# A change to a kernel

A Trainium2 kernel in Tile for eight cores. Each change is traced through the code before it is run; then its result is given, and at the end why.

## The inputs

From the reference program:

~~~python
D_MODEL = 1024
BATCH = 1
SEQ = 512
DEPTH = 1
CONV_A_CH = 512
CONV_A_WIDTH = 31
CONV_A_LN_EPS = 1e-5
RWKV_HEADS = 8
RWKV_HEAD = 64
RWKV_DIM = RWKV_HEADS * RWKV_HEAD
LORA_W = 64
LORA_A = 64
LORA_G = 128
RWKV_GN_EPS = 64e-5
LRU_DIM = 1024
LRU_HEADS = 8
LRU_BLOCK = LRU_DIM // LRU_HEADS
LRU_CONV = 4
LRU_C = 8.0
N_EXPERTS = 64
TOP_K = 8
N_GROUPS = 8
TOPK_GROUPS = 4
EXPERT_FF = 256
SHARED_FF = 256
ROUTED_SCALE = 2.5
MOE_BLOCK = 128
NORM_EPS = 1e-6
N_BRANCH = 3
N_MOD = 6
COLS_A = 2 * CONV_A_CH
COLS_B = 3 * RWKV_DIM + LORA_W + LORA_A + LORA_G
COLS_C = 2 * LRU_DIM
COLS_G = N_BRANCH * D_MODEL
IN_COLS = COLS_A + COLS_B + COLS_C + COLS_G
MIX_SPLITS = (COLS_A, COLS_A + COLS_B, COLS_A + COLS_B + COLS_C)
RWKV_SPLITS = (RWKV_DIM, 2 * RWKV_DIM, 3 * RWKV_DIM, 3 * RWKV_DIM + LORA_W,
               3 * RWKV_DIM + LORA_W + LORA_A)
kernel_name = 'adaln_hybrid_conv_rwkv7_rglru_moe'
~~~

## The kernel

This version passes the check below. Parts that the changes do not touch are left out, as marked.

~~~python
import numpy as np
import ml_dtypes
import concourse.bass as bass
# ... lines 4 to 9 stand in the diff
CORES = ("core_a", "core_b", "hbm")
GROUPS = [list(range(8))]
DBG = None
# ... lines 13 to 27 left out
def kernel(tc, ins, outs):
    nc = tc.nc
    PE, DVE, ACT, POOL, SP = nc.tensor, nc.vector, nc.scalar, nc.gpsimd, nc.sync
    pid = SP.partition_id()
# ... lines 32 to 52 left out
    cst_d = nc.inline_tensor(packs, name="cst_pack")
    oneh = np.zeros((8, 8, 128), np.float32)
    for e in range(8):
        oneh[e, e, :] = 1.0
    oneh_d = nc.inline_tensor(oneh.astype(ml_dtypes.bfloat16), name="cst_oneh")
    selm = np.zeros((128, 4, 64), np.float32)
    for t in range(4):
# ... lines 60 to 65 stand in the diff
    es = contextlib.ExitStack()
# ... lines 67 to 76 stand in the diff
                tag = ("r", "in")[cyc[0] % 2] if cyc[0] % 5 < 4 else "r"
                cyc[0] += 1
            pool = psM_[0] if tag == "ps" else psA
            return pool.tile(list(shape), dt, tag=tag, name="psb", bufs=NB[tag])
        psM_ = [None]
# ... lines 82 to 88 stand in the diff
            return ap.unsqueeze(1).to_broadcast([ap.shape[0], 4, ap.shape[1]])
        m_hl = keep.tile([128, 2, 512], BF16, name="m_hl")
        mod2 = keep.tile([128, 256], F32, name="mod2")
        xown = keep.tile([128, 512], BF16, name="xown")
        sA = keep.tile([128, 512], BF16, name="sA")
        sB = keep.tile([128, 512], BF16, name="sB")
        sC = keep.tile([128, 512], BF16, name="sC")
        gates = keep.tile([128, 3, 512], F32, name="gates")
        onesf = keep.tile([128, 128], F32, name="onesf")
        POOL.memset(onesf[:], 1.0)
        ones = onesf[:]
# ... lines 100 to 107 left out
        P1 = p1.enter_context(tc.sbuf_pool(name="p1", bufs=1))
        dgp = p1.enter_context(tc.sbuf_pool(name="dgp", bufs=2))
# ... lines 110 to 130 stand in the diff
        POOL.memset(rst[:].rearrange("p (i t) -> p i t", t=64)[:, :, 0:1], 0.0)
        nxt = [0]
        def addcol(parts, eng=SP):
            j = nxt[0]
            nxt[0] += 1
            for base, ap in parts:
                n = ap.shape[0]
                eng.dma_start(out=colb[base:base + n, j:j + 1], in_=ap.rearrange("(p o) -> p o", o=1))
            return j
        def cast(a, b):
            DVE.tensor_copy(out=colf[:, a:b], in_=colb[:, a:b])
        def one(k, eng=SP, base=0):
            return addcol([(base, ins[k][0])], eng)
        wq = ins["w_in"][0]
        def ldw(dst0, off, n):
# ... lines 146 to 182 stand in the diff
        SP.dma_start(out=gnb_[:, 0, :], in_=ins["gn_b_g"][0].partition_broadcast(128))
        SP.dma_start(out=gnb_[:, 1, :], in_=ins["gn_b_b"][0].partition_broadcast(128))
        c_cab, c_lag, c_lab = (addcol([(0, ins[k][0]), (64, ins[k][0])]) for k in ("conv_a_b", "ln_a_g", "ln_a_b"))
# ... lines 186 to 188 left out
        assert nxt[0] <= NC, nxt[0]
        SP.dma_start(out=colb[:, c_cw:c_cw + 4], in_=ins["conv_c_w"][0].rearrange("m c -> c m"))
        SP.dma_start(out=lwa[:, 0, :], in_=ins["lru_wa"][0, 0])
        SP.dma_start(out=lwa[:, 1, :], in_=ins["lru_wx"][0, 0])
# ... lines 193 to 197 left out
        SP.dma_start(out=oneh_s[:], in_=oneh_d[:, :, :])
        SP.dma_start(out=lowm_s[:], in_=lowm_d[:, :, :])
        SP.dma_start(out=rw[:], in_=ins["router_w"][0].rearrange("(p c) n -> p c n", c=8))
        SP.dma_start(out=shw[:, :, 0:32], in_=ins["sh_w1"][0].rearrange("(p c) n -> p c n", c=8))
        SP.dma_start(out=shw[:, :, 32:64], in_=ins["sh_w3"][0].rearrange("(p c) n -> p c n", c=8))
        SP.dma_start(out=shw2[:], in_=ins["sh_w2"][0])
        for j in range(2):
# ... lines 205 to 211 stand in the diff
        ACT.activation(cs[:], ccol[:], AF.Tanh, scale=0.5)
        DVE.scalar_tensor_tensor(cs[:], cs[:], 1.0, ccol[:], OP.add, OP.mult)
# ... lines 214 to 221 stand in the diff
        mod1 = P0.tile([128, 2], F32, name="mod1")
        DVE.tensor_reduce(mod1[:], pm[:, 0:4].rearrange("p (b h) -> p b h", h=2), AX.X, OP.add)
        DVE.tensor_tensor(mod1[:], mod1[:], adab1[:], OP.add)
        modg = P0.tile([128, 8, 2], F32, name="modg")
        def gather(dst, src, pattern="R p f -> S p R f", kind="repeat"):
            with tc.collective(replica_groups=GROUPS, shared_outs=[dst], sems=1) as cc:
                inc = cc.remote_dma_broadcast_einops(dst, src, remote_sem=cc.sems[0], **{kind: pattern})
                cc.wait_inc(cc.sems[0], inc, acquire=[dst])
# ... lines 230 to 267 stand in the diff
        ACT.activation(S(0), lam, AF.Abs)
        ACT.activation(S(1), S(0), AF.Exp, scale=-1.0)
        DVE.tensor_scalar(S(2), S(1), 1.0, None, OP.add)
        ACT.activation(S(3), S(2), AF.Ln)
        DVE.tensor_scalar(S(4), S(2), -1.0, None, OP.add)
        DVE.tensor_scalar(S(5), S(4), 0.0, None, OP.is_equal)
        DVE.tensor_scalar(S(4), S(4), 1e-30, None, OP.max)
        DVE.reciprocal(S(4), S(4))
        DVE.scalar_tensor_tensor(S(3), S(3), S(4), S(5), OP.mult, OP.add)
        DVE.tensor_tensor(S(3), S(3), S(1), OP.mult)
        DVE.tensor_scalar(S(6), lam, -1.0, 0.0, OP.mult, OP.max)
# ... lines 279 to 308 stand in the diff
                try:
                    next(g)
                except StopIteration as e:
                    return e.value
        def wt(shape=(128, 512), dt=F32, tag="wt"):
            nbuf = 2 if tag in ("evac", "pp", "shd", "th", "fe") else 1
            return W1.tile(list(shape), dt, tag=tag, name=tag, bufs=nbuf)
# ... lines 316 to 324 left out
        def split(hi, lo, src):
            ACT.copy(hi, src)
            DVE.tensor_tensor(lo, src, hi, OP.subtract)
        def colsum(srcs):
            pc_ = bank()
            for si, s_ in enumerate(srcs):
                for i in range(4):
# ... lines 332 to 395 stand in the diff
                hh_ = slice(64 * h, 64 * h + 64)
                for si, s_ in enumerate((uc, uq)):
                    for i in range(2):
                        PE.matmul(st_ps[h][:, 2 * si + i:2 * si + i + 1], s_[hh_, 128 * i:128 * i + 128], ones[hh_, 0:1], start=True, stop=True)
                DVE.tensor_copy(out=stl[:].rearrange("p (s i) -> p s i", s=2)[:, :, 2 * h:2 * h + 2], in_=st_ps[h][:, 0:4].rearrange("p (s i) -> p s i", s=2))
            stg = P1.tile([128, 8, 8], F32, name="stg")
            gather(stg[:], stl[:])
# ... lines 403 to 419 left out
            ACT.activation(tla[:], ga[:], AF.Tanh, scale=la)
            ACT.activation(aa[:], ga[:], AF.Exp, scale=la)
            a2 = wt(tag="evac")
            POOL.tensor_tensor(a2[:], aa[:], aa[:], OP.mult)
            DVE.scalar_tensor_tensor(a2[:], a2[:], 1.0, tla[:], OP.add, OP.mult)
            ACT.activation(a2[:], a2[:], AF.Sqrt, scale=-1.0)
            POOL.tensor_tensor(gx[:], gx[:], xc[:], OP.mult)
# ... lines 427 to 433 stand in the diff
            POOL.tensor_tensor(yg[:], yg[:], tg[:], OP.mult)
            ACT.activation(yg[:], yg[:], AF.Tanh, scale=0.7978845608028654)
# ... lines 436 to 453 stand in the diff
            lh = P1.tile([128, 2, 256], BF16, name="lh")
            split(lh[:, 0, :], lh[:, 1, :], ln[:])
            for h in range(2):
                for l in range(2):
                    (ACT.copy if l else DVE.tensor_copy)(sA[64 * l:64 * l + 64, 256 * h:256 * h + 256], lh[64 * h:64 * h + 64, l, :])
            yield
            yield "tail"
            pm2 = fb((128, 256))
            cb2 = wt((128, 8, 2, 64), BF16, tag="sgc")
            DVE.tensor_copy(out=cb2[:], in_=chl[:].unsqueeze(3).to_broadcast([128, 8, 2, 64]))
            for c in range(8):
                if c % 2 == 1:
                    yield
                for h in range(2):
                    for j in range(2):
# ... lines 469 to 475 stand in the diff
                held[0] = next(sg_, "end")
                n -= 1
        def through(m):
            while held[0] != m and held[0] != "end":
                held[0] = next(sg_, "end")
            held[0] = next(sg_, "end")
# ... lines 482 to 493 stand in the diff
        def mix(out, pp, d, a, b, cmu):
            DVE.scalar_tensor_tensor(out, d[a:b, :], colf[a:b, cmu:cmu + 1], pp[a:b, 1:513], OP.mult, OP.add)
        rT = P1.tile([64, 512], F32, name="rT")
        kT = P1.tile([64, 512], F32, tag="q9", name="kT")
        KpV = P1.tile([128, 512], F32, tag="q11", name="KpV")
# ... lines 499 to 504 stand in the diff
        kx = P1.tile([64, 512], F32, tag="q8", name="kx")
# ... lines 506 to 538 stand in the diff
        DVE.tensor_scalar(hb0[:, 1:2], C(c_a0), 0.5, None, OP.mult)
        ACT.activation(sg[:], zp[0:64, :], AF.Tanh, bias=hb0[:, 0:1], scale=0.5)
        DVE.tensor_scalar(sg[:], sg[:], 0.5, 0.5, OP.mult, OP.add)
# ... lines 542 to 547 stand in the diff
        Pd = P1.tile([64, 512], F32, tag="q15", name="Pd")
        Pi = P1.tile([64, 512], F32, tag="q6", name="Pi")
        Pv = P1.tile([64, 512], F32, tag="q7", name="Pv")
        cm = wt(tag="sq")
        POOL.tensor_tensor(cm[0:64, :], cum[:], sg[:], OP.subtract)
        ACT.activation(Pd[:], cum[:], AF.Exp, scale=-LW)
        ACT.activation(Pi[:], cum[:], AF.Exp, scale=LW)
# ... lines 555 to 571 left out
        DVE.tensor_copy(out=pcs[:], in_=Pd[:, 63::64])
# ... lines 573 to 580 left out
        XT = [P1.tile([128, 4, 128], F32, tag=("q0", "q2")[i], name="XT%d" % i) for i in range(2)]
        X = [P1.tile([128, 4, 128], F32, tag=("q1", "q3")[i], name="X%d" % i) for i in range(2)]
        bc2 = lambda ap: ap.unsqueeze(1).to_broadcast([128, 2, 128])
        def scores(src, o0, o1):
            for hf in range(2):
                pS = bank((128, 2, 2, 128))
                for i in range(2):
                    q = 2 * hf + i
# ... lines 589 to 597 stand in the diff
        for q in range(4):
            PE.matmul(pM[:, q, :], ART[:, q, 0, :], BT[:, 128 * q:128 * q + 128], start=True, stop=True)
        DVE.tensor_tensor(X[0][:], pM[:], bc4(mN16), OP.mult)
        DVE.tensor_tensor(XT[0][:], MT[:], bc4(mN16T), OP.mult)
        ET = [P1.tile([128, 4, 128], F32, tag=("q4", "q5")[i], name="ET%d" % i) for i in range(2)]
        POOL.tensor_tensor(ET[0][:], MT[:], bc4(mE32T), OP.mult)
# ... lines 604 to 610 stand in the diff
            for q in range(4):
# ... lines 612 to 618 stand in the diff
            PE.transpose(tA[:, 128 * i:128 * i + 128], ABp[:, 128 * i:128 * i + 128], identf)
        for i in range(4):
            PE.transpose(tK[:, 128 * i:128 * i + 128], KpV[:, 128 * i:128 * i + 128], identf)
# ... lines 622 to 625 left out
        ACT.copy(ANV[:, :, 0:64], v4(tA)[:, :, 0:64])
        ACT.copy(Bp_t[:], v4(tA)[:, :, 64:128])
        ACT.copy(KV_t[:], v4(tK))
# ... lines 629 to 635 stand in the diff
                    PE.matmul(pNV[:, q, :], NT[:, q, :], KV_t[:, q, 64:128], start=True, stop=True)
                ACT.copy(ANV[:, :, 64:128], pNV[:])
            n = 1 - cur
            x2 = mm4(XT[cur], X[cur])
            ACT.copy(X[n][:], x2[:])
            if lev < 2:
# ... lines 642 to 664 stand in the diff
        rk_ = wt((64, 512), tag="evac")
        DVE.scalar_tensor_tensor(rk_[:], rT[:], C(c_rk), kh[:], OP.mult, OP.mult)
# ... lines 667 to 669 left out
        DVE.tensor_copy(out=bs[:], in_=pb_[:, 0:4])
# ... lines 671 to 691 stand in the diff
        QT = P1.tile([64, 512], F32, tag="q13", name="QT")
        DVE.tensor_tensor(v4(QT), pQ[:].rearrange("p (i t) -> p i t", i=4), ART[:, :, 1, :], OP.add)
        pG = [bank((64, 4, 64)), bank((64, 4, 64))]
        pH = [bank((64, 4, 64)), bank((64, 4, 64))]
        for q in range(4):
            for h in range(2):
                sl = slice(64 * h, 64 * h + 64)
# ... lines 699 to 704 stand in the diff
        DVE.tensor_tensor(GT[:].rearrange("p q h t -> p (q h) t"), i64.unsqueeze(1).to_broadcast([64, 8, 64]), pcb, OP.mult)
        for h in range(2):
            DVE.tensor_tensor(GT[:, :, h, :], GT[:, :, h, :], pG[h][:], OP.add)
# ... lines 708 to 716 stand in the diff
        for c in range(1, 8):
            if c < 7:
                pS = bank((64, 64))
                PE.matmul(pS[:], GT[:, c // 2, c % 2, :], ST[:, c, :], start=True, stop=True)
# ... lines 721 to 727 stand in the diff
        mv2 = P1.tile([128, 4, 4], F32, name="mv2")
        ACT.copy(Y[:], pY[:])
        DVE.tensor_reduce(mv2[:, 0, :], pY[:], AX.X, OP.add)
        DVE.tensor_scalar(mv2[:, 0, :], mv2[:, 0, :], 1.0 / 64, None, OP.mult)
        DVE.tensor_tensor(Y[:], Y[:], mv2[:, 0, :].unsqueeze(2).to_broadcast([128, 4, 64]), OP.subtract)
        ACT.activation(yq[:], Y[:], AF.Square)
# ... lines 734 to 740 stand in the diff
        DVE.tensor_tensor(Y[:], Y[:], mv2[:, 2, :].unsqueeze(2).to_broadcast([128, 4, 64]), OP.mult)
        DVE.tensor_tensor(Y[:], Y[:], bon[:], OP.add)
        DVE.tensor_tensor(Y[:], Y[:], gg[:], OP.mult)
        pYT = bank((64, 512))
        for q in range(4):
            PE.transpose(pYT[:, 128 * q:128 * q + 128], Y[:, q, :], identf)
# ... lines 747 to 758 left out
        PR = pr.enter_context(tc.sbuf_pool(name="pr", bufs=1, side="right"))
# ... lines 760 to 763 left out
        rA = PR.tile([128, 8, 512], BF16, name="rA")
        rC = PR.tile([128, 8, 512], BF16, name="rC")
        for h in range(2):
            SP.dma_start(out=pjA[64 * h:64 * h + 64, :, :], in_=ins["proj_a"][0].rearrange("(r c) n -> c r n", c=64))
            SP.dma_start(out=pjB[64 * h:64 * h + 64, :, :], in_=ins["proj_b"][0].rearrange("(r c) n -> c r n", c=64))
        SP.dma_start(out=pjC[:], in_=ins["proj_c"][0].rearrange("(r c) n -> c r n", c=128))
        SP.dma_start(out=wout[:], in_=ins["w_out"][0].rearrange("(c p) n -> p c n", p=128))
# ... lines 771 to 788 stand in the diff
            load13(e)
        def project(w, r):
            p = bank()
# ... lines 792 to 889 left out
        DVE.max(out=top[:], in_=mkf)
        rep = P2.tile([64, 64], F32, name="rep")
        DVE.match_replace(out=rep[:], in_to_replace=top[:], in_values=mkf, imm_value=-3e30)
# ... lines 893 to 924 left out
        for e in range(8):
            for f in range(2):
                q1 = bank()
                q3 = bank()
# ... lines 929 to 945 left out
        SP.dma_start(out=selb[:], in_=sel_d[:, :, :])
# ... lines 947 to 972 left out
~~~

## The check

Each version is built for the chip and then run in the instruction-level simulator with its race detector on. The run must end, and the outputs must be finite and agree with the reference within bounds. A version can fail by a data race, a semaphore race, a deadlock, NaN or inf, wrong values, a read of memory that it has not written, or a refusal by the build. The simulator fills memory that was never written with NaN and refuses most reads of bytes that still belong to an earlier tile. Tile gives a tile its slot at its first write; tiles of one tag take their slots in the order in which the code first writes them, while other ready work may be reordered; a deadlock over slots is found when the kernel is built.

## Change 1, to the kernel above

~~~diff
--- before.py
+++ after.py
@@ -4,6 +4,7 @@
 from concourse import mybir
 F32 = mybir.dt.float32
 BF16 = mybir.dt.bfloat16
+F32R = mybir.dt.float32r
 AF = mybir.ActivationFunctionType
 OP = mybir.AluOpType
 AX = mybir.AxisListType
@@ -60,6 +61,10 @@
         for p in range(128):
             selm[p, t, 16 * t + p % 16] = 1.0
     sel_d = nc.inline_tensor(selm.astype(ml_dtypes.bfloat16), name="cst_sel")
+    tscm = np.zeros((128, 1), np.float32)
+    tscm[96:104] = 1.0
+    tscm[104:120] = 0.5
+    tsc_d = nc.inline_tensor(tscm, name="cst_tsc")
     lowm = np.broadcast_to((np.arange(8)[None, :] < np.arange(8)[:, None]).astype(np.float32)[None], (64, 8, 8)).copy()
     lowm_d = nc.inline_tensor(lowm, name="cst_low")
     import contextlib
@@ -67,10 +72,9 @@
     with es:
         keep = es.enter_context(tc.sbuf_pool(name="keep", bufs=1))
         psx = contextlib.ExitStack()
-        psA = psx.enter_context(tc.psum_pool(name="psa", bufs=1))
         mode = ["cyc"]
         cyc = [0]
-        NB = {"r": 3, "in": 2, "f": 2, "ps": 8}
+        NB = {"r": 3, "in": 2, "f": 3, "ps": 8}
         def bank(shape=(128, 512), dt=F32):
             tag = mode[0]
             if tag == "cyc":
@@ -82,7 +86,6 @@
         cst = keep.tile([128, 8, 128], F32, name="cst")
         identf = cst[:, 0, :]
         mU, mUI, mN16, mN16T, mE32T, mE64T, pairm = (cst[:, i, :] for i in range(1, 8))
-        identb = keep.tile([128, 128], BF16, name="identb")
         oneh_s = keep.tile([8, 8, 128], BF16, name="oneh_s")
         lowm_s = keep.tile([64, 8, 8], F32, name="lowm_s")
         def bc4(ap):
@@ -110,21 +113,22 @@
         W1 = p1.enter_context(tc.sbuf_pool(name="w1p", bufs=1))
         p0 = contextlib.ExitStack()
         P0 = p0.enter_context(tc.sbuf_pool(name="p0", bufs=1, side="right"))
-        x_tok = P0.tile([128, 4, 1024], BF16, tag="xx", name="x_tok")
+        x_tok = P0.tile([128, 4, 1024], BF16, tag="x8", name="x_tok")
         ccol = P0.tile([128, 8], BF16, name="ccol")
-        ada1 = P0.tile([128, 8, 256], BF16, name="ada1")
+        ada1 = P0.tile([128, 8, 512], BF16, tag="xl", name="ada1")
         adab1 = P0.tile([128, 2], BF16, name="adab1")
         ada2 = P1.tile([128, 8, 512], BF16, name="ada2")
         adab2 = P1.tile([128, 256], BF16, name="adab2")
-        wi = P0.tile([128, 8, 1216], BF16, name="wi")
+        wi = P0.tile([128, 8, 1024], BF16, name="wi")
         NC = 30
         colb = P1.tile([128, NC], BF16, name="colb")
         colf = P1.tile([128, NC], F32, name="colf")
-        wup = P1.tile([128, 64], BF16, name="wup")
+        wup = P1.tile([64, 2, 64], BF16, name="wup")
         gup = P1.tile([128, 64], BF16, name="gup")
         rst = P1.tile([64, 512], BF16, name="rst")
         wcol = P1.tile([128, 32], BF16, name="wcol")
         lwa = P1.tile([128, 2, 128], BF16, name="lwa")
+        POOL.memset(wi[:, :, 200:224], 0.0)
         POOL.memset(colb[:], 0.0)
         POOL.memset(wcol[:], 0.0)
         POOL.memset(rst[:], 1.0)
@@ -146,37 +150,39 @@
             SP.dma_start(out=wi[:, :, dst0:dst0 + n], in_=wq[:, off if isinstance(off, slice) else bass.ds(off, n)].rearrange("(c p) n -> p c n", p=128))
         mu = ins["mu_b"][0]
         SP.dma_start(out=ccol[:], in_=ins["c"][0, :].rearrange("(c p) -> p c", p=128))
-        SP.dma_start(out=ada1[:], in_=ins["ada_w"][0, :, bass.ds(pid * 256, 256)].rearrange("(c p) n -> p c n", p=128))
+        SP.dma_start(out=ada1[:, :, 0:256], in_=ins["ada_w"][0, :, bass.ds(pid * 256, 256)].rearrange("(c p) n -> p c n", p=128))
         SP.dma_start(out=adab1[:], in_=ins["ada_b"][0, bass.ds(pid * 256, 256)].rearrange("(b p) -> p b", p=128))
         ACT.dma_start(out=x_tok[:, 0:2, :], in_=ins["x"][0, 0:256].rearrange("(i p) d -> p i d", p=128))
-        ACT.dma_start(out=x_tok[:, 2:4, :], in_=ins["x"][0, 256:512].rearrange("(i p) d -> p i d", p=128))
+        SP.dma_start(out=x_tok[:, 2:4, :], in_=ins["x"][0, 256:512].rearrange("(i p) d -> p i d", p=128))
         SP.dma_start(out=cst[:, 0, :], in_=cst_d[:, 0, :])
         SP.dma_start(out=colb[:, 0:8], in_=ins["norm1"][0].rearrange("(c p) -> p c", p=128))
         nxt[0] = 8
         c_lam = one("lru_lambda")
         ldw(0, pid * 64 + 1024, 64)
         ldw(64, pid * 64 + 1536, 64)
-        ldw(128, slice(2560, 2688), 128)
-        ldw(384, pid * 64 + 2048, 64)
-        ldw(256, slice(2688, 2816), 128)
+        ldw(128, pid * 64 + 2048, 64)
+        ldw(192, pid * 8 + 2624, 8)
+        ldw(224, pid * 8 + 2560, 8)
+        ldw(232, pid * 16 + 2688, 16)
         c_w0, c_a0, c_kk, c_ka = (one(k) for k in ("w0", "a0", "k_k", "k_a"))
-        SP.dma_start(out=wup[0:64, :], in_=ins["w_up"][0])
-        SP.dma_start(out=wup[64:128, :], in_=ins["a_up"][0])
+        SP.dma_start(out=wup[:, 0, :], in_=ins["w_up"][0])
+        SP.dma_start(out=wup[:, 1, :], in_=ins["a_up"][0])
         SP.dma_start(out=gup[:], in_=ins["g_up"][0])
         SP.dma_start(out=cst[:, 1:8, :], in_=cst_d[:, 1:8, :])
-        c_mx = addcol([(0, mu[1536:1664])])
         c_mrk = addcol([(0, mu[bass.ds(pid * 64, 64)]), (64, mu[bass.ds(pid * 64 + 512, 64)])])
-        c_mv = addcol([(0, mu[bass.ds(pid * 64 + 1024, 64)])])
-        c_mg = addcol([(0, mu[1664:1792])])
+        c_mv = addcol([(0, mu[bass.ds(pid * 64 + 1024, 64)]), (64, mu[bass.ds(pid * 8 + 1600, 8)]),
+                       (96, mu[bass.ds(pid * 8 + 1536, 8)]), (104, mu[bass.ds(pid * 16 + 1664, 16)])])
+        tsc = P1.tile([128, 1], F32, name="tsc")
+        SP.dma_start(out=tsc[:], in_=tsc_d[:, :])
         c_e1 = nxt[0]
-        ldw(448, pid * 64, 64)
-        ldw(512, pid * 64 + 512, 64)
+        ldw(256, pid * 64, 64)
+        ldw(320, pid * 64 + 512, 64)
+        for b in range(3):
+            ldw(640 + 128 * b, pid * 128 + 4864 + 1024 * b, 128)
+        ldw(384, pid * 128 + 2816, 128)
+        ldw(512, pid * 128 + 3840, 128)
         SP.dma_start(out=wcol[0:64, 0:31], in_=ins["conv_a_w"][0].rearrange("m c -> c m"))
         SP.dma_start(out=wcol[64:128, 0:31], in_=ins["conv_a_w"][0].rearrange("m c -> c m"))
-        for b in range(3):
-            ldw(832 + 128 * b, pid * 128 + 4864 + 1024 * b, 128)
-        ldw(576, pid * 128 + 2816, 128)
-        ldw(704, pid * 128 + 3840, 128)
         c_rk = addcol([(0, ins["r_k"][0, 0])])
         gnb_ = P1.tile([128, 2, 64], BF16, name="gnb_")
         gnr = P1.tile([128, 2, 64], F32, name="gnr")
@@ -205,7 +211,6 @@
             SP.dma_start(out=n2b[64 * j:64 * j + 64, :], in_=ins["norm2"][0, 512 * j:512 * j + 512].partition_broadcast(64))
             SP.dma_start(out=fnb[64 * j:64 * j + 64, :], in_=ins["final_norm"][512 * j:512 * j + 512].partition_broadcast(64))
         SP.dma_start(out=rbias[:], in_=ins["router_bias"][0].partition_broadcast(64))
-        DVE.tensor_copy(out=identb[:], in_=identf)
         C = lambda j, a=0, b=64: colf[a:b, j:j + 1]
         cs = P0.tile([128, 8], F32, name="cs")
         chl = P1.tile([128, 8, 2], BF16, name="chl")
@@ -214,8 +219,8 @@
         DVE.tensor_scalar(cs[:], cs[:], 0.5, None, OP.mult)
         DVE.tensor_copy(out=chl[:, :, 0], in_=cs[:])
         DVE.tensor_tensor(chl[:, :, 1], cs[:], chl[:, :, 0], OP.subtract)
-        mode[0] = "r"
-        pm = bank()
+        psA = psx.enter_context(tc.psum_pool(name="psa", bufs=1))
+        pm = psA.tile([128, 512], F32, tag="f", name="psb", bufs=3)
         for b in range(2):
             for c in range(8):
                 PE.matmul(pm[:, 2 * b:2 * b + 2], ada1[:, c, 128 * b:128 * b + 128], chl[:, c, :], start=c == 0, stop=c == 7)
@@ -230,38 +235,58 @@
         gather(modg[:], mod1[:])
         ssq = P0.tile([128, 4], F32, name="ssq")
         junk = P0.tile([128, 1024], BF16, name="junk")
-        for i in range(4):
-            ACT.activation(junk[:], x_tok[:, i, :], AF.Square, accum_out=ssq[:, i:i + 1])
+        junk2 = P0.tile([128, 1024], BF16, name="junk2")
         chalf = P1.tile([128, 8], F32, name="chalf")
         POOL.memset(chalf[:], -0.5)
         sv = P0.tile([128, 4], F32, name="sv")
-        DVE.tensor_scalar(sv[:], ssq[:], 1.0 / 1024, 1e-6, OP.mult, OP.add)
         sr = P0.tile([128, 4], F32, name="sr")
-        POOL.tensor_tensor(sr[:], sv[:], chalf[:, 0:4], OP.pow)
+        xs = P0.tile([128, 4, 1024], F32, tag="xx", name="xs")
+        for h in range(2):
+            i = 2 * h
+            hs = slice(i, i + 2)
+            ACT.activation(junk[:], x_tok[:, i, :], AF.Square, accum_out=ssq[:, i:i + 1])
+            DVE.scalar_tensor_tensor(junk2[:], x_tok[:, i + 1, :], 1.0, x_tok[:, i + 1, :], OP.mult, OP.mult, accum_out=ssq[:, i + 1:i + 2])
+            DVE.tensor_scalar(sv[:, hs], ssq[:, hs], 1.0 / 1024, 1e-6, OP.mult, OP.add)
+            POOL.tensor_tensor(sr[:, hs], sv[:, hs], chalf[:, hs], OP.pow)
+            ACT.activation(xs[:, i, :], x_tok[:, i, :], AF.Copy, scale=sr[:, i:i + 1])
+            DVE.tensor_scalar(xs[:, i + 1, :], x_tok[:, i + 1, :], sr[:, i + 1:i + 2], None, OP.mult)
         def bcast(cols4, bk=None):
             dg = dgp.tile([128, 4, 128], F32, tag="dg", name="dg")
             DVE.tensor_tensor(dg[:], bc4(identf), cols4.unsqueeze(2).to_broadcast([128, 4, 128]), OP.mult)
             pb = (bk or bank)()
             PE.matmul(pb[:], ones, dg[:].rearrange("p i t -> p (i t)"), start=True, stop=True)
             return pb
-        xT = P0.tile([128, 8, 512], BF16, name="xT")
-        mode[0] = "cyc"
-        for c in range(8):
-            pt = bank((128, 512), BF16)
-            for i in range(4):
-                PE.transpose(pt[:, 128 * i:128 * i + 128], x_tok[:, i, 128 * c:128 * c + 128], identb[:])
-            (ACT.copy if c % 2 else DVE.tensor_copy)(xT[:, c, :], pt[:])
-        mode[0] = "r"
-        s_ps = bcast(sr[:])
-        s_b = P0.tile([128, 512], F32, name="s_b")
-        ACT.copy(s_b[:], s_ps[:])
+        onesr = P1.tile([128, 128], F32R, name="onesr")
+        POOL.tensor_copy(out=onesr[:], in_=ones)
+        def bcast2(cols4):
+            hl_ = P1.tile([128, 2, 4], F32R, tag="hl_", name="hl_")
+            DVE.tensor_copy(out=hl_[:, 0, :], in_=cols4)
+            DVE.tensor_tensor(hl_[:, 1, :], cols4, hl_[:, 0, :], OP.subtract)
+            pb = psA.tile([128, 512], F32, tag="f", name="psb", bufs=NB["f"])
+            for h in range(2):
+                dg = dgp.tile([128, 4, 128], F32R, tag="dg", name="dgr")
+                DVE.tensor_tensor(dg[:], bc4(identf), hl_[:, h, :].unsqueeze(2).to_broadcast([128, 4, 128]), OP.mult)
+                PE.matmul(pb[:], onesr[:], dg[:].rearrange("p i t -> p (i t)"), start=h == 0, stop=h == 1)
+            return pb
+        tags = ("in", "in", "r", "r", "r", "f", "f", "f")
+        pxt = [psA.tile([128, 512], F32, tag=t_, name="psb", bufs=NB[t_]) for t_ in tags]
+        for i in range(4):
+            for c in range(8):
+                PE.transpose(pxt[c][:, 128 * i:128 * i + 128], xs[:, i, 128 * c:128 * c + 128], identf)
         cast(0, 9)
         acol = P0.tile([128, 8], F32, name="acol")
         mgf = modg[:].rearrange("p r b -> p (r b)")
         DVE.scalar_tensor_tensor(acol[:], mgf[:, 8:16], 1.0, colf[:, 0:8], OP.add, OP.mult)
-        shl = P0.tile([128, 8, 2], BF16, name="shl")
-        DVE.tensor_copy(out=shl[:, :, 0], in_=mgf[:, 0:8])
-        DVE.tensor_tensor(shl[:, :, 1], mgf[:, 0:8], shl[:, :, 0], OP.subtract)
+        xh = P0.tile([128, 8, 512], BF16, tag="x8", name="xh")
+        xl = P0.tile([128, 8, 512], BF16, tag="xl", name="xl")
+        hf = P0.tile([128, 8, 512], F32, tag="xx", name="hf")
+        for c in range(8):
+            if c in (1, 3, 4, 5, 7):
+                ACT.activation(hf[:, c, :], pxt[c][:], AF.Identity, bias=mgf[:, c:c + 1], scale=acol[:, c:c + 1])
+            else:
+                DVE.tensor_scalar(hf[:, c, :], pxt[c][:], acol[:, c:c + 1], mgf[:, c:c + 1], OP.mult, OP.add)
+            ACT.copy(xh[:, c, :], hf[:, c, :])
+            (POOL if c in (3, 6) else DVE).tensor_tensor(xl[:, c, :], hf[:, c, :], xh[:, c, :], OP.subtract)
         sp = P1.tile([128, 8], F32, name="sp")
         lam = colf[:, c_lam:c_lam + 1]
         S = lambda i: sp[:, i:i + 1]
@@ -279,30 +304,16 @@
         DVE.tensor_tensor(S(3), S(3), S(6), OP.add)
         DVE.tensor_scalar(S(3), S(3), -8.0, None, OP.mult)
         la = S(3)
-        xh = P0.tile([128, 8, 512], BF16, tag="xx", name="xh")
-        xl = xT
-        for c in range(8):
-            ACT.activation(xh[:, c, :], xT[:, c, :], AF.Copy, scale=acol[:, c:c + 1])
-            DVE.scalar_tensor_tensor(xl[:, c, :], xT[:, c, :], acol[:, c:c + 1], xh[:, c, :], OP.mult, OP.subtract)
-        biasps = psA.tile([128, 32], F32, tag="bias", name="biasps")
-        bcol = P1.tile([128, 16], F32, name="bcol")
-        nb = [0]
-        def projg(off, M, hl=True, tag="f"):
-            w = lambda c: wi[:, c, off:off + M]
-            p = psA.tile([128, 512], F32, tag=tag, name="psb", bufs=2)
-            j = nb[0]
-            nb[0] += 1
+        def projg(off, M, tag="f", hl=True):
+            p = psA.tile([128, 512], F32, tag=tag, name="psb", bufs=NB[tag])
             for c in range(8):
-                PE.matmul(p[0:M, :], w(c), xh[:, c, :], start=c == 0, stop=c == 7 and not hl)
+                w = wi[:, c, off:off + M]
+                PE.matmul(p[0:M, :], w, xh[:, c, :], start=c == 0, stop=c == 7 and not hl)
                 if hl:
-                    PE.matmul(p[0:M, :], w(c), xl[:, c, :], start=False, stop=c == 7)
+                    PE.matmul(p[0:M, :], w, xl[:, c, :], start=False, stop=c == 7)
                 if c % (2 if hl else 4) == 1 + 2 * (not hl):
                     yield
-            bp = biasps[:, 2 * j:2 * j + 2]
-            for c in range(8):
-                PE.matmul(bp[0:M, :], w(c), shl[:, c, :], start=c == 0, stop=c == 7)
-            DVE.tensor_reduce(bcol[0:M, j:j + 1], bp[0:M, :], AX.X, OP.add)
-            return p, bcol[:, j:j + 1]
+            return p
         def proj(*a, **k):
             g = projg(*a, **k)
             while True:
@@ -332,64 +343,42 @@
                     PE.matmul(pc_[:, 4 * si + i:4 * si + i + 1], s_[:, 128 * i:128 * i + 128], ones[0:64, 0:1], start=True, stop=True)
             return pc_
         def fb(shape=(128, 512), dt=F32):
-            return psA.tile(list(shape), dt, tag="f", name="psb", bufs=2)
+            return psA.tile(list(shape), dt, tag="f", name="psb", bufs=NB["f"])
+        def gate(b):
+            pgt = yield from projg(640 + 128 * b, 128, hl=b < 2)
+            ACT.activation(gates[:, b, :], pgt[:], AF.Tanh, scale=0.5)
         def side():
-            def gate(b):
-                pgt, bgt = yield from projg(832 + 128 * b, 128, hl=b < 2)
-                t = wt(tag="fe")
-                DVE.tensor_tensor(t[:], pgt[:], s_b[:], OP.mult)
-                hg = P1.tile([128, 1], F32, name="hg%d" % b)
-                DVE.tensor_scalar(hg[:], bgt[:], 0.5, None, OP.mult)
-                ACT.activation(gates[:, b, :], t[:], AF.Tanh, bias=hg[:], scale=0.5)
-            pA, bA = yield from projg(448, 128)
-            tAe = wt(tag="fe")
-            DVE.tensor_tensor(tAe[:], pA[:], s_b[:], OP.mult)
+            pA = yield from projg(256, 128)
             sga = wt((64, 512), tag="sgc")
-            hbA = P1.tile([128, 1], F32, name="hbA")
-            DVE.tensor_scalar(hbA[:], bA[:], 0.5, None, OP.mult)
-            ACT.activation(sga[:], tAe[64:128, :], AF.Tanh, bias=hbA[64:128, :], scale=0.5)
-            DVE.tensor_scalar(sga[:], sga[:], 0.5, 0.5, OP.mult, OP.add)
-            u = wt((64, 512), tag="sgb")
-            DVE.scalar_tensor_tensor(u[:], tAe[0:64, :], bA[0:64, :], sga[:], OP.add, OP.mult)
+            ACT.activation(sga[:], pA[64:128, :], AF.Tanh, scale=0.5)
             up = P1.tile([128, 288], F32, name="up")
             POOL.memset(up[0:64, 0:30], 0.0)
-            ACT.copy(up[0:64, 30:286], u[:, 0:256])
-            DVE.tensor_copy(out=up[64:128, 0:286], in_=u[:, 226:512])
-            wcf = P1.tile([128, 32], F32, name="wcf")
-            DVE.tensor_copy(out=wcf[:], in_=wcol[:])
-            uc = P1.tile([128, 256], F32, name="uc")
-            ucp = P1.tile([128, 256], F32, tag="ucp", name="ucp")
-            uct = P1.tile([128, 256], F32, name="uct", tag="uct", bufs=2)
-            NPT = 12
-            POOL.tensor_scalar(ucp[:], up[:, 0:256], wcf[:, 0:1], None, OP.mult)
-            for m in range(1, NPT):
-                if m > 1:
-                    uct = P1.tile([128, 256], F32, name="uct", tag="uct", bufs=2)
-                POOL.tensor_scalar(uct[:], up[:, m:m + 256], wcf[:, m:m + 1], None, OP.mult)
-                POOL.tensor_tensor(ucp[:], ucp[:], uct[:], OP.add)
-            DVE.tensor_scalar(uc[:], up[:, NPT:NPT + 256], wcf[:, NPT:NPT + 1], C(c_cab, 0, 128), OP.mult, OP.add)
-            for m in range(NPT + 1, 31):
-                DVE.scalar_tensor_tensor(uc[:], up[:, m:m + 256], wcf[:, m:m + 1], uc[:], OP.mult, OP.add)
-            DVE.tensor_tensor(uc[:], uc[:], ucp[:], OP.add)
-            px_, bx_ = yield from projg(704, 128, hl=False)
-            tx = wt(tag="fe")
-            DVE.tensor_tensor(tx[:], px_[:], s_b[:], OP.mult)
+            DVE.scalar_tensor_tensor(up[0:64, 30:286], sga[:, 0:256], 1.0, pA[0:64, 0:256], OP.add, OP.mult)
+            DVE.scalar_tensor_tensor(up[64:128, 0:286], sga[:, 226:512], 1.0, pA[0:64, 226:512], OP.add, OP.mult)
+            uph = P1.tile([128, 2, 286], BF16, name="uph")
+            ACT.copy(uph[:, 0, :], up[:, 0:286])
+            DVE.tensor_tensor(uph[:, 1, :], up[:, 0:286], uph[:, 0, :], OP.subtract)
+            px_ = yield from projg(512, 128, hl=False)
             xp = P1.tile([128, 515], F32, name="xp")
             POOL.memset(xp[:, 0:3], 0.0)
-            ACT.activation(xp[:, 3:515], tx[:], AF.Identity, bias=bx_[:])
+            ACT.copy(xp[:, 3:515], px_[:])
+            puc = fb((128, 256))
+            for m in range(31):
+                for h in range(2):
+                    PE.matmul(puc[:], dgc[:, m, :], uph[:, h, m:m + 256], start=m == 0 and h == 0, stop=m == 30 and h == 1)
+                if m % 4 == 3:
+                    yield
+            uc = P1.tile([128, 256], F32, name="uc")
+            ACT.activation(uc[:], puc[:], AF.Identity, bias=C(c_cab, 0, 128))
+            uq = P1.tile([128, 256], F32, name="uq")
+            ACT.activation(uq[:], uc[:], AF.Square)
             xc = P1.tile([128, 512], F32, name="xc")
             DVE.tensor_scalar(xc[:], xp[:, 0:512], colf[:, c_cw:c_cw + 1], colf[:, c_cb:c_cb + 1], OP.mult, OP.add)
             for j in range(1, 4):
                 DVE.scalar_tensor_tensor(xc[:], xp[:, j:j + 512], colf[:, c_cw + j:c_cw + j + 1], xc[:], OP.mult, OP.add)
             xcb = P1.tile([128, 512], BF16, name="xcb")
             ACT.copy(xcb[:], xc[:])
-            yield from gate(0)
-            pg_, bg_ = yield from projg(576, 128, hl=False)
-            tg = wt(tag="tg")
-            DVE.tensor_tensor(tg[:], pg_[:], s_b[:], OP.mult)
             yield "stats"
-            uq = P1.tile([128, 256], F32, name="uq", tag="uct", bufs=2)
-            ACT.activation(uq[:], uc[:], AF.Square)
             st_ps = [fb(), fb()]
             stl = P1.tile([128, 8], F32, name="stl")
             for h in range(2):
@@ -427,7 +416,6 @@
             DVE.tensor_tensor(a2[:], a2[:], gx[:], OP.mult)
             hh = wt(tag="ga")
             DVE.tensor_tensor_scan(hh[:], aa[:], a2[:], 0.0, OP.mult, OP.add)
-            ACT.activation(tg[:], tg[:], AF.Identity, bias=bg_[:])
             yg = wt(tag="gx")
             ACT.activation(yg[:], tg[:], AF.Square)
             DVE.tensor_scalar(yg[:], yg[:], 0.044715, 1.0, OP.mult, OP.add)
@@ -436,18 +424,16 @@
             DVE.scalar_tensor_tensor(yg[:], yg[:], 1.0, tg[:], OP.add, OP.mult)
             DVE.scalar_tensor_tensor(sC[:], yg[:], 0.5, hh[:], OP.mult, OP.mult)
             yield
-            yield from gate(1)
-            yield from gate(2)
             yield "bcast"
             ra, mra = meanvar(st[:], 512, 1e-5)
-            rb_, mb_ = bcast(ra, fb), bcast(mra, fb)
-            ln = P1.tile([128, 256], F32, tag="ucp", name="ln")
+            rb_, mb_ = bcast2(ra), bcast2(mra)
+            ln = P1.tile([128, 256], F32, name="ln")
             for h in range(2):
                 sl = slice(64 * h, 64 * h + 64)
                 DVE.tensor_tensor(ln[sl, :], uc[sl, :], rb_[sl, 256 * h:256 * h + 256], OP.mult)
                 DVE.tensor_tensor(ln[sl, :], ln[sl, :], mb_[sl, 256 * h:256 * h + 256], OP.subtract)
             DVE.tensor_scalar(ln[:], ln[:], C(c_lag, 0, 128), C(c_lab, 0, 128), OP.mult, OP.add)
-            sla = P1.tile([128, 256], F32, name="sla", tag="uct", bufs=2)
+            sla = P1.tile([128, 256], F32, name="sla", tag="sla")
             ACT.activation(sla[:], ln[:], AF.Tanh, scale=0.5)
             DVE.tensor_scalar(sla[:], sla[:], 0.5, 0.5, OP.mult, OP.add)
             DVE.tensor_tensor(ln[:], ln[:], sla[:], OP.mult)
@@ -469,7 +455,18 @@
                         PE.matmul(pm2[64 * j:64 * j + 64, :], cb2[:, c, h, :], ada2[:, c, 256 * j:256 * j + 256], start=c == 0 and h == 0, stop=c == 7 and h == 1)
             DVE.tensor_tensor(mod2[:], pm2[:], adab2[:], OP.add)
             yield "end"
+        tg = wt(tag="tg")
+        def gates12():
+            pg_ = yield from projg(384, 128, hl=False)
+            ACT.copy(tg[:], pg_[:])
+            yield from gate(0)
+            yield from gate(1)
+            yield from gate(2)
         sg_ = side()
+        g12 = gates12()
+        def fill2(n):
+            for _ in range(n):
+                next(g12, None)
         held = [None]
         def fill(n=1):
             while n > 0 and not held[0]:
@@ -482,12 +479,9 @@
         ms = tc.manual_schedule(engines={mybir.EngineType.PE})
         ms.__enter__()
         def shifted(off, M, cmu):
-            p, bc = proj(off, M, tag="in")
-            t = wt(tag="evac")
-            DVE.tensor_tensor(t[0:M, :], p[0:M, :], s_b[0:M, :], OP.mult)
-            pp = wt((128, 513), tag="pp")
-            POOL.memset(pp[0:M, 0:1], 0.0)
-            ACT.activation(pp[0:M, 1:513], t[0:M, :], AF.Identity, bias=bc[0:M, :])
+            p = proj(off, M, tag="in")
+            pp = pps.pop(0)
+            ACT.copy(pp[0:M, 1:513], p[0:M, :])
             d = wt(tag="shd")
             DVE.tensor_tensor(d[0:M, :], pp[0:M, 0:512], pp[0:M, 1:513], OP.subtract)
             return pp, d
@@ -499,6 +493,19 @@
         ABp = P1.tile([128, 512], F32, tag="q10", name="ABp")
         vT = P1.tile([64, 512], F32, name="vT")
         cast(9, c_e1)
+        pps = [P1.tile([128, 513], F32, name="pp%d" % i) for i in range(2)]
+        for pp_ in pps:
+            POOL.memset(pp_[:, 0:1], 0.0)
+        wupr = P1.tile([64, 2, 64], F32, name="wupr")
+        gupr = P1.tile([128, 64], F32, name="gupr")
+        POOL.tensor_copy(out=wupr[:], in_=wup[:])
+        POOL.tensor_copy(out=gupr[:], in_=gup[:])
+        wcf = P1.tile([128, 32], F32, name="wcf")
+        POOL.tensor_scalar(wcf[:], wcol[:], 0.5, None, OP.mult)
+        dgc = P1.tile([128, 31, 128], BF16, name="dgc")
+        for m0, m1 in [(4 * i, min(4 * i + 4, 31)) for i in range(8)]:
+            n_ = m1 - m0
+            POOL.tensor_tensor(dgc[:, m0:m1, :], identf.unsqueeze(1).to_broadcast([128, n_, 128]), wcf[:, m0:m1].unsqueeze(2).to_broadcast([128, n_, 128]), OP.mult)
         pp, d = shifted(0, 128, c_mrk)
         mix(rT[:], pp, d, 0, 64, c_mrk)
         mix(kT[:], pp, d, 64, 128, c_mrk)
@@ -506,33 +513,38 @@
         DVE.tensor_scalar(kx[:], kT[:], C(c_kk), None, OP.mult)
         sq = wt(tag="sq")
         ACT.activation(sq[0:64, :], kx[:], AF.Square)
-        pp, d = shifted(128, 128, c_mx)
-        xwa = P1.tile([128, 512], F32, tag="q0", name="xwa")
-        mix(xwa[:], pp, d, 0, 128, c_mx)
+        pp, d = shifted(128, 120, c_mv)
+        lw = P1.tile([128, 512], F32, name="lw")
+        mix(lw[64:120, :], pp, d, 64, 120, c_mv)
+        ACT.activation(lw[96:120, :], lw[96:120, :], AF.Tanh, scale=tsc[96:120, :])
+        XW = P1.tile([64, 512], F32, tag="q0", name="XW")
+        XA = P1.tile([64, 512], F32, tag="q2", name="XA")
+        XG = P1.tile([128, 512], F32, tag="q1", name="XG")
+        with tc.collective(replica_groups=GROUPS, shared_outs=[XW[:], XA[:], XG[:]], sems=3) as cc:
+            pat = "R p f -> S (R p) f"
+            incs = [cc.remote_dma_broadcast_einops(o, i_, remote_sem=cc.sems[k_], repeat=pat)
+                    for k_, (o, i_) in enumerate(((XW[:], lw[96:104, :]), (XA[:], lw[64:72, :]), (XG[:], lw[104:120, :])))]
+            for k_, o in enumerate((XW, XA, XG)):
+                cc.wait_inc(cc.sems[k_], incs[k_], acquire=[o[:]])
+        mix(vT[:], pp, d, 0, 64, c_mv)
+        DVE.tensor_copy(out=KpV[64:128, :], in_=vT[:])
         kn = colsum([sq[0:64, :]])
         knm = P1.tile([128, 4], F32, name="knm")
         DVE.tensor_scalar(knm[:], kn[:, 0:4], 1e-24, None, OP.max)
         knr = P1.tile([128, 4], F32, name="knr")
         POOL.tensor_tensor(knr[:], knm[:], chalf[:, 0:4], OP.pow)
-        pp, d = shifted(384, 64, c_mv)
-        mix(vT[:], pp, d, 0, 64, c_mv)
-        DVE.tensor_copy(out=KpV[64:128, :], in_=vT[:])
+        cast(c_e1, NC)
+        DVE.tensor_copy(out=gnr[:], in_=gnb_[:])
+        fill(5)
         knb = bcast(knr[:])
+        fill(3)
         DVE.tensor_tensor(kx[:], kx[:], knb[0:64, :], OP.mult)
-        th = wt(tag="th")
-        ACT.activation(th[0:64, :], xwa[0:64, :], AF.Tanh)
-        xwh = P1.tile([128, 2, 512], BF16, tag="q2", name="xwh")
-        split(xwh[0:64, 0, :], xwh[0:64, 1, :], th[0:64, :])
-        split(xwh[64:128, 0, :], xwh[64:128, 1, :], xwa[64:128, :])
+        sxh = P1.tile([128, 512], F32, name="sxh")
         zp = bank()
         ap_ = bank()
-        for h in range(2):
-            PE.matmul(zp[0:64, :], wup[0:64, :], xwh[0:64, h, :], start=h == 0, stop=h == 1)
-        for h in range(2):
-            PE.matmul(ap_[0:64, :], wup[64:128, :], xwh[64:128, h, :], start=h == 0, stop=h == 1)
-        pp, d = shifted(256, 128, c_mg)
-        xg = P1.tile([128, 512], F32, tag="q1", name="xg")
-        mix(xg[:], pp, d, 0, 128, c_mg)
+        PE.matmul(zp[0:64, :], wupr[:, 0, :], XW[:], start=True, stop=True)
+        PE.matmul(ap_[0:64, :], wupr[:, 1, :], XA[:], start=True, stop=True)
+        fill(20)
         sg = P1.tile([64, 512], F32, tag="q4", name="sg")
         hb0 = P1.tile([64, 2], F32, name="hb0")
         DVE.tensor_scalar(hb0[:, 0:1], C(c_w0), 0.5, None, OP.mult)
@@ -542,6 +554,7 @@
         aT = P1.tile([64, 512], F32, tag="q12", name="aT")
         ACT.activation(aT[:], ap_[0:64, :], AF.Tanh, bias=hb0[:, 1:2], scale=0.5)
         DVE.tensor_scalar(aT[:], aT[:], 0.5, 0.5, OP.mult, OP.add)
+        POOL.tensor_scalar(sxh[:], XG[:], 0.5, 0.5, OP.mult, OP.add)
         cum = P1.tile([64, 512], F32, tag="q5", name="cum")
         DVE.tensor_tensor_scan(cum[:], rst[:], sg[:], 0.0, OP.mult, OP.add)
         LW = 0.6065306597126334
@@ -589,9 +602,6 @@
                     PE.matmul(pS[:, i, :, :].rearrange("p a t -> p (a t)"), src[:, 128 * q:128 * q + 128], ART[:, q, :, :].rearrange("p a t -> p (a t)"), start=True, stop=True)
                 DVE.tensor_tensor(o0[:, 2 * hf:2 * hf + 2, :], pS[:, :, 0, :], bc2(mU), OP.mult)
                 DVE.tensor_tensor(o1[:, 2 * hf:2 * hf + 2, :], pS[:, :, 1, :], bc2(mUI), OP.mult)
-        cast(c_e1, NC)
-        DVE.tensor_copy(out=gnr[:], in_=gnb_[:])
-        fill(8)
         mode[0] = "cyc"
         scores(BT, MT, RBT)
         pM = bank((128, 4, 128))
@@ -604,7 +614,6 @@
         POOL.tensor_tensor(ET[1][:], MT[:], bc4(mE64T), OP.mult)
         T = P1.tile([128, 4, 128], F32, tag="q6", name="T")
         TT = P1.tile([128, 4, 128], F32, tag="q7", name="TT")
-        DVE.tensor_tensor(T[:], X[0][:], bc4(identf), OP.add)
         DVE.tensor_tensor(TT[:], XT[0][:], bc4(identf), OP.add)
         def mm4(lhs, rhs):
             p = bank((128, 4, 128))
@@ -612,7 +621,6 @@
                 PE.matmul(p[:, q, :], lhs[:, q, :], rhs[:, q, :], start=True, stop=True)
             return p
         cur = 0
-        fill(1)
         tA = bank()
         tK = bank()
         for i in range(4):
@@ -629,7 +637,6 @@
         for lev in range(3):
             if lev == 1:
                 scores(KT, NT, RKT)
-            fill(1)
             if lev == 2:
                 pNV = bank((128, 4, 64))
                 for q in range(4):
@@ -642,23 +649,21 @@
                 x2t = mm4(X[cur], XT[cur])
                 ACT.copy(XT[n][:], x2t[:])
             else:
-                fill(1)
-            tn = mm4(TT, X[n])
+                fill2(1)
             ttn = mm4(X[n], TT)
-            DVE.tensor_tensor(T[:], T[:], tn[:], OP.add)
             DVE.tensor_tensor(TT[:], TT[:], ttn[:], OP.add)
             cur = n
-        sxg = wt(tag="th")
-        ACT.activation(sxg[:], xg[:], AF.Tanh, scale=0.5)
-        DVE.tensor_scalar(sxg[:], sxg[:], 0.5, 0.5, OP.mult, OP.add)
-        sxh = P1.tile([128, 2, 512], BF16, tag="q3", name="sxh")
-        split(sxh[:, 0, :], sxh[:, 1, :], sxg[:])
+        fill2(1)
+        ptt = bank((128, 4, 128))
+        for q in range(4):
+            PE.transpose(ptt[:, q, :], TT[:, q, :], identf)
+        ACT.copy(T[:], ptt[:])
         mode[0] = "f"
         through("stats")
+        fill2(2)
         gp = bank((128, 4, 64))
         for q in range(4):
-            for h in range(2):
-                PE.matmul(gp[:, q, :], sxh[:, h, 128 * q:128 * q + 128], gup[:], start=h == 0, stop=h == 1)
+            PE.matmul(gp[:, q, :], sxh[:, 128 * q:128 * q + 128], gupr[:], start=True, stop=True)
         gg = P1.tile([128, 4, 64], F32, name="gg")
         ACT.copy(gg[:], gp[:])
         mode[0] = "cyc"
@@ -671,21 +676,24 @@
         for q in range(4):
             DVE.scalar_tensor_tensor(bon[:, q, :], KV_t[:, q, 64:128], bs[:, q:q + 1], gnr[:, 1, :], OP.mult, OP.add)
         F = P1.tile([128, 4, 128], F32, tag="q8", name="F")
+        fill2(1)
+        through("ax")
         for lev in range(2):
             f = mm4(ET[lev], T)
             ACT.copy(F[:], f[:])
-            fill(1)
+            fill2(2)
             ttn = mm4(F, TT)
             if lev == 0:
-                through("ax")
                 tn = mm4(TT, F)
                 DVE.tensor_tensor(T[:], T[:], tn[:], OP.subtract)
             DVE.tensor_tensor(TT[:], TT[:], ttn[:], OP.subtract)
-        fill(2)
+            if lev == 0:
+                fill2(2)
+        fill2(4)
         pT = mm4(TT, ANV)
         nT = P1.tile([128, 4, 128], F32, tag="q10", name="nT")
         ACT.mul(nT[:], pT[:], -1.0)
-        fill(2)
+        fill2(2)
         pQ = bank((64, 512))
         for q in range(4):
             PE.matmul(pQ[:, 128 * q:128 * q + 128], nT[:, q, 0:64], RBT[:, q, :], start=True, stop=True)
@@ -699,6 +707,7 @@
                 PE.matmul(pG[h][:, q, :], nT[sl, q, 0:64], Bp_t[sl, q, :], start=True, stop=True)
                 PE.matmul(pH[h][:, q, :], KV_t[sl, q, 0:64], KV_t[sl, q, 64:128], start=True, stop=False)
                 PE.matmul(pH[h][:, q, :], Bp_t[sl, q, :], nT[sl, q, 64:128], start=False, stop=True)
+        fill2(20)
         GT = P1.tile([64, 4, 2, 64], F32, tag="q12", name="GT")
         Hs = P1.tile([64, 4, 2, 64], F32, tag="q14", name="Hs")
         i64 = identf[0:64, 0:64]
@@ -708,9 +717,10 @@
             ACT.copy(Hs[:, :, h, :], pH[h][:])
         ST = P1.tile([64, 8, 64], F32, tag="q15", name="ST")
         DVE.tensor_copy(out=ST[:, 1, :], in_=Hs[:, 0, 0, :])
-        mode[0] = "in"
+        mode[0] = "f"
         pY = bank((128, 4, 64))
         mode[0] = "r"
+        through("bcast")
         for q in range(4):
             PE.matmul(pY[:, q, :], RKT[:, q, :], KV_t[:, q, 64:128], start=q == 0, stop=False, skip_group_check=True)
             PE.matmul(pY[:, q, :], RBT[:, q, :], nT[:, q, 64:128], start=False, stop=False, skip_group_check=True)
@@ -721,7 +731,7 @@
                 DVE.tensor_tensor(ST[:, c + 1, :], pS[:], Hs[:, c // 2, c % 2, :], OP.add)
             PE.matmul(pY[64 * (c % 2):64 * (c % 2) + 64, c // 2, :], QT[:, 64 * c:64 * c + 64], ST[:, c, :], start=False, stop=c >= 6, skip_group_check=True)
             if c < 7:
-                fill(1)
+                fill2(1)
         mode[0] = "cyc"
         Y = P1.tile([128, 4, 64], F32, name="Y")
         yq = P1.tile([128, 4, 64], F32, name="yq")
@@ -734,7 +744,7 @@
         DVE.tensor_reduce(mv2[:, 1, :], yq[:], AX.X, OP.add)
         DVE.tensor_scalar(mv2[:, 1, :], mv2[:, 1, :], 1.0 / 64, 64e-5, OP.mult, OP.add)
         POOL.tensor_tensor(mv2[:, 2, :], mv2[:, 1, :], chalf[:, 0:4], OP.pow)
-        through("bcast")
+        fill2(20)
         through("tail")
         fill(3)
         DVE.tensor_tensor(Y[:], Y[:], gnr[:, 0, :].unsqueeze(1).to_broadcast([128, 4, 64]), OP.mult)
@@ -771,18 +781,18 @@
         def load13(e):
             SP.dma_start(out=w1t[e][:], in_=ins["exp_w1"][0, e].rearrange("(p c) n -> p c n", c=8))
             SP.dma_start(out=w3t[e][:], in_=ins["exp_w3"][0, e].rearrange("(p c) n -> p c n", c=8))
-        gather(rC[:], sC[:])
+        with tc.collective(replica_groups=GROUPS, shared_outs=[rA[:], rC[:]], sems=2) as cc:
+            ia = cc.remote_dma_broadcast_einops(rA[:], sA[:], remote_sem=cc.sems[0], repeat="R p f -> S p R f")
+            ic = cc.remote_dma_broadcast_einops(rC[:], sC[:], remote_sem=cc.sems[1], repeat="R p f -> S p R f")
+            cc.wait_inc(cc.sems[0], ia, acquire=[rA[:]])
+            cc.wait_inc(cc.sems[1], ic, acquire=[rC[:]])
         p1.close()
         psx.close()
         psM_[0] = es.enter_context(tc.psum_pool(name="psm", bufs=1))
         mode[0] = "ps"
         PB = pr.enter_context(tc.sbuf_pool(name="pb", bufs=1, side="right"))
         rB = PB.tile([128, 8, 512], BF16, name="rB")
-        with tc.collective(replica_groups=GROUPS, shared_outs=[rA[:], rB[:]], sems=2) as cc:
-            ia = cc.remote_dma_broadcast_einops(rA[:], sA[:], remote_sem=cc.sems[0], repeat="R p f -> S p R f")
-            ib = cc.remote_dma_broadcast_einops(rB[:], sB[:], remote_sem=cc.sems[1], repeat="R p f -> S p R f")
-            cc.wait_inc(cc.sems[0], ia, acquire=[rA[:]])
-            cc.wait_inc(cc.sems[1], ib, acquire=[rB[:]])
+        gather(rB[:], sB[:])
         for e in range(NPRE):
             POOL.tensor_copy(out=w1t[e][0:1, 0, 0:1], in_=rB[0:1, 0, 0:1])
             POOL.tensor_copy(out=w3t[e][0:1, 0, 0:1], in_=rB[0:1, 0, 0:1])
~~~

### Trace

1. The diff in order.
 - `F32R`, `tsc_d`: a dtype name and a 128x1 constant.
 - `NB["f"]` 2 to 3, `biasps` dropped, `psA` opened later; `identb` dropped.
 - P0 tags: `x8` (x_tok, xh), `xl` (ada1, xl), `xx` (xs, hf); `wi` 1216 to 1024 columns with a memset of 200:224.
 - New column offsets, and `c_mv` in four parts.
 - The norm scales x in fp32 before the transpose into eight banks `pxt`; shift and scale are folded into `hf`.
 - `projg` without bias; `bcast2` with F32R.
 - Conv A as 31x2 matmuls over `dgc`; `gates12` is a second generator.
 - LoRA inputs sharded over cores and gathered into XW, XA, XG.
 - `T` rebuilt by transposing `TT`; fill counts moved; `pY` in tag f.
 - rA joins the rC collective, rB is gathered alone.

2. PSUM count. Before: r 3 + in 2 + f 2 + bias 1 = 8. After: 3 + 2 + 3 = 8. `pm` takes one f slot and is read by `mod1`. `pxt` then needs 2 in, 3 r and 3 f, all eight banks. Does the eighth bank wait on anything later? It waits only on the `mod1` reduction of `pm`, which precedes it. Each fp32 row of 512 is 2 KiB, one bank.

3. Columns of `wi`. rk 0:128; v 128:192; a 192:200; zero 200:224; w 224:232; g 232:248; A 256:384; C gate 384:512; C x 512:640; gates 640:1024. B starts at 1024, so v is 2048, w 2560, a 2624, g 2688. For pid 7: w 2616:2624, a 2680:2688, g 2800:2816, all in range. `shifted(128, 120, ...)` reads 128:248, every column written. Output rows: v 0:64, a 64:72, zeros 72:96, w 96:104, g 104:120. `c_mv` uses bases 0, 64, 96, 104 with mu 1600 for a, 1536 for w and 1664 for g. The rows agree, and `colb` is memset first. `tscm` gives 1.0 on 96:104 and 0.5 on 104:120, so w gets tanh and g gets tanh(x/2), completed by `POOL.tensor_scalar(sxh[:], XG[:], 0.5, 0.5, ...)`.

4. The norm. Trip h=0 handles rows 0 and 1, h=1 rows 2 and 3; `hs` covers both `ssq` columns before `sv` reads them. `chalf` is memset before the loop. POOL touches SBUF only. `xs` is fully written by the four ACT/DVE scalings. `hf` shares `xx` with `xs`: does any `hf` write free-run over `xs`? `hf` takes the slot when all transposes of `xs` are done, and those do not wait on `hf`. `xh` follows x_tok, and `xl` follows ada1, whose last readers are the `pm` matmuls. No cycle. ada1 is written on 0:256 and read on 0:256 only.

5. Bias. `mgf[:, 0:8]` is the shift, as in the removed `shl`; `acol` is (1 + scale) * norm1. So `hf` equals the modulated input, and the old `s_b` and `bcol` terms belong nowhere else in the printed code. POOL takes `xl` for c 3 and 6 from `hf` and `xh`, both SBUF. This closes.

6. Conv A. `up` lacks the factor 0.5 of the sigmoid: `(tanh + 1) * pA`. `wcf = 0.5 * wcol` restores it. Row half 1 takes 226:512, 286 columns; half 0 takes 30 zeros plus 256. Tap 30 reads 30:286, inside 286. `dgc` is built in blocks 0:4, ..., 28:31 before the first `fill`. `C(c_cab)` needs `cast(c_e1, NC)`, which now stands before `fill(5)`. The DVE write to partitions 64:128 has one SBUF tensor, `sga`, and one PSUM input, so the limit of one PSUM tensor input that the Trainium skill gives in its page on PSUM is kept.

7. Side trips. `fill(5)`: pA yields at c = 1, 3, 5, 7; the fifth trip makes `uph` and px_ c 0:3. `fill(3)`: px_ c 7; puc m 0:3; m 4:7. `fill(20)`: m 11, 15, 19, 23, 27, then m 30, `uc`, `xc`, and "stats", where it stops. No f tile is live then.

8. `g12` trips, with tag f. Lev 2 `fill2(1)`: pg_ c 0:3. The next `fill2(1)`: c 7. `through("stats")` takes two `st_ps`: live pg_, st0, st1, three of three. The stl copies free two without needing a later PE step. `fill2(2)` copies `tg`, then gate 0 runs to c 3. `gp` makes two live. `fill2(1)`: c 5. Is `tg` written before `yg` reads it? The copy is in the third trip; `through("ax")` comes after the fifth, and the printed `yg` lines lie after "stats". The "ax" marker and some bank uses stand in left-out lines 403 to 419; those ran with two f banks, and one open gate tile leaves two.

9. Rest of `g12`: lev 0 `fill2(2)` finishes gate 0 and starts gate 1; the next `fill2(2)` reaches c 5; lev 1 `fill2(2)` ends gate 1 and starts gate 2 (c 0:3); `fill2(4)` finishes. `next(g12, None)` absorbs the end. All gates are written before later use.

10. `pY`: the bank is named before `through("bcast")` but first written after it. `rb_` and `mb_` take f slots first, `pY` the third. The `ln` reads free the first two with no dependence on pY. Its first matmul has start=True, q=0, which on trn2 clears the bits of the whole bank over the written quadrants; later q overwrite and then add. No other group lies in that bank.

11. The removed `mode[0] = "r"` lines leave "cyc" for kn, knb, zp, ap_: r, in, r, in. Both `shifted` tiles in "in" were copied out before. Four live pG and pH banks: the ten-long pattern r in r in r in r in r r gives at most three r and two in within any four. No deadlock.

12. `bcast2`: hi and lo in F32R, `lo = cols4 - hi`, two matmuls into one fp32 bank, start then stop. `onesr` is written by a POOL copy, `dgr` by DVE in the same dtype, so both operands are F32R. `dg` and `dgr` are each 2 KiB a partition in a two-slot tag.

13. The sharded gather. Sources `lw[96:104]`, `lw[64:72]`, `lw[104:120]` are written by `mix` and, from 96 on, by ACT. Pattern `S (R p) f`: eight ranks of 8 rows give 64, of 16 rows give 128, matching XW, XA and XG. Three semaphores, one per transfer, each waited with its own increment. Could a completion be taken for another? `cc.sems[k_]` is distinct per k_. Readers of the tiles follow the acquire. Later q0, q1, q2 owners (XT, X) come after the zp, ap_ and `sxh` reads. Whether the helper takes a rank placed on the partition axis is not printed.

14. `T`: TT holds the transposed inverse through the levels, because `mm4(X[n], TT)` updates it alone; transposing it gives T. `T` is not read before `ACT.copy(T[:], ptt[:])`. The product order agrees with the removed `tn` update since all factors are powers of one matrix.

15. Matmul operands: `wupr` fp32 with XW fp32, K=64 at partition 0; `sxh` with `gupr`, K=128. Both are legal and fully written. `pps` holds two tiles, and `shifted` is called twice.

16. Ends. `sA` is written before "tail" and `sC` earlier, so the rA and rC collective follows both. rB is gathered after `PB` opens; the wait lies in `gather`.

17. Space. P0 rises by about 9 KiB (xx +8, xl +4, xT -8, x8 +8, wi -3, junk2 +2, s_b -2); P1 and W1 taken together rise too (among others dgc 7.75, lw 2, sxh 2 against th 4, sgb 2, uct 2). The total cannot be formed from the printed lines.

18. Weighing. No fault is met. The riskiest new access is the read of XW, XA and XG, closed by `cc.wait_inc(cc.sems[k_], incs[k_], acquire=[o[:]])`; next is tag f at three live, closed by the stl and `ln` reads. What remains open is the space total and the partition pattern of the gather. A pass is expected.

Verdict before the run: it passes the check (chance of passing: 75 in 100).

### Result

The version passed the check.

## Why change 1 passed

A near version read memory that it had not written, or went out of bounds:

~~~text
concourse.bass_interp.WorkerFailure: Worker process crashed during simulation: 2 (exit code 1), 3 (exit code 1), 5 (exit code 1), 7 (exit code 1)
Worker 2 raised RuntimeError: Attempt to read data for sbuf tensor tg_366 (id: 57) accessed memory that's uninitialized
(The other workers' errors are in this exception's `raised`, and on stderr.)
~~~

From that version to this one:

~~~diff
--- before.py
+++ after.py
@@ -661,4 +661,5 @@
         mode[0] = "f"
         through("stats")
+        fill2(2)
         gp = bank((128, 4, 64))
         for q in range(4):
@@ -676,9 +677,10 @@
             DVE.scalar_tensor_tensor(bon[:, q, :], KV_t[:, q, 64:128], bs[:, q:q + 1], gnr[:, 1, :], OP.mult, OP.add)
         F = P1.tile([128, 4, 128], F32, tag="q8", name="F")
+        fill2(1)
         through("ax")
         for lev in range(2):
             f = mm4(ET[lev], T)
             ACT.copy(F[:], f[:])
-            fill2(2 - lev)
+            fill2(2)
             ttn = mm4(F, TT)
             if lev == 0:
@@ -688,9 +690,9 @@
             if lev == 0:
                 fill2(2)
-        fill2(1)
+        fill2(4)
         pT = mm4(TT, ANV)
         nT = P1.tile([128, 4, 128], F32, tag="q10", name="nT")
         ACT.mul(nT[:], pT[:], -1.0)
-        fill2(1)
+        fill2(2)
         pQ = bank((64, 512))
         for q in range(4):
@@ -706,4 +708,5 @@
                 PE.matmul(pH[h][:, q, :], KV_t[sl, q, 0:64], KV_t[sl, q, 64:128], start=True, stop=False)
                 PE.matmul(pH[h][:, q, :], Bp_t[sl, q, :], nT[sl, q, 64:128], start=False, stop=True)
+        fill2(20)
         GT = P1.tile([64, 4, 2, 64], F32, tag="q12", name="GT")
         Hs = P1.tile([64, 4, 2, 64], F32, tag="q14", name="Hs")
~~~

The easiest place to break is `tg`. It is created outside both generators, written by `ACT.copy(tg[:], pg_[:])` in `gates12`, and read in `side` by `ACT.activation(yg[:], tg[:], AF.Square)`. Only the order of the `fill2` and `through` calls puts the write first in the code.

`projg(384, 128, hl=False)` yields at c = 3 and c = 7, so the copy runs on the third `next(g12, None)`. The lev 2 `fill2(1)` and the `fill2(1)` after the levels give two. This version then has `fill2(2)` after `through("stats")` and `fill2(1)` before `through("ax")`: five in all before the code behind "ax".

The near version lacks both calls and reaches `through("ax")` with two trips. Its next `fill2(2 - lev)` stands later. The message names the tile: "sbuf tensor tg_366 ... accessed memory that's uninitialized". The reading instruction is not named; it is likely the Square. The "ax" marker's own line is left out.

The rule comes from the code and the message: Tile orders a read after writes that the code issues earlier, so a read issued before any write finds unwritten memory or bytes that still belong to an earlier tile. Either added call alone would supply the third trip (not run).

The trace in hindsight. The forecast was right. Step 8 decided it: "The copy is in the third trip; `through("ax")` comes after the fifth" recounts to 2 + 2 + 1 = 5, and is the very order that the near version breaks.

Step 18 ranked the XW, XA and XG reads as riskiest; the near run shows `tg` as a risk that was met, which step 8 had already closed. Step 8 rests partly on left-out lines for the "ax" marker. The pass settles, for the simulator, step 13's doubt about the partition pattern and step 17's unformed space total. What the chip would do is not run.

To carry over. When one generator writes a tile that another reads, count the yields up to the write and the `next` calls made before the driver passes the marker in front of the read.
